# A change to a kernel

A Trainium2 kernel in raw Bass. Each change is traced through the code before it is run; then its result is given, and at the end why.

## The inputs

From the reference program:

~~~python
D_MODEL = 2048
BATCH = 1
SEQ = 256
DEPTH = 1
FOX_HEADS = 8
FOX_HEAD_DIM = 128
FOX_WIDTH = FOX_HEADS * FOX_HEAD_DIM
ATTN_BLOCK = 128
MLSTM_HEADS = 4
MLSTM_QK_DIM = 128
MLSTM_V_DIM = 256
MLSTM_QK_WIDTH = MLSTM_HEADS * MLSTM_QK_DIM
MLSTM_V_WIDTH = MLSTM_HEADS * MLSTM_V_DIM
MLSTM_CONV = 4
MLSTM_CHUNK = 128
MIX_WIDTH = FOX_WIDTH + MLSTM_V_WIDTH
IN_SPLITS = (FOX_WIDTH, FOX_WIDTH, FOX_WIDTH, FOX_HEADS, MLSTM_QK_WIDTH, MLSTM_QK_WIDTH, MLSTM_V_WIDTH, MLSTM_HEADS, MLSTM_HEADS, MLSTM_V_WIDTH)
IN_WIDTH = 3 * FOX_WIDTH + FOX_HEADS + 2 * MLSTM_QK_WIDTH + 2 * MLSTM_V_WIDTH + 2 * MLSTM_HEADS
PEER_HEADS = 8
PEER_KEY_DIM = 256
PEER_N_KEYS = 128
PEER_TOPK = 16
PEER_N_EXPERTS = PEER_N_KEYS * PEER_N_KEYS
PEER_TOKEN_BLOCK = 128
NORM_EPS = 1e-6
MEM_LEN = 256
RMS_EPS = 1e-6
DN_HEAD_DIM = 128
DN_WIDTH = D_MODEL // 2
DN_HEADS = DN_WIDTH // DN_HEAD_DIM
DN_CONV = 4
DN_CHUNK = 64
RW_HEAD_DIM = 64
RW_WIDTH = D_MODEL - DN_WIDTH
RW_DECAY_LORA = 64
def setup_inputs(seed=0):
    out = dict(first_inputs(seed))
    for name, value in second_inputs(seed + 1).items():
        if name != "x":
            out[name + "_2"] = value
    return out
def setup_inputs(seed=0):
    import zlib
    import numpy as np
    out = dict(_drawn_inputs(seed))
    spreads = {}
    factors = {'mlstm_conv_b': 3.554,
     'mlstm_i_bias': 8.0,
     'mix_norm_w_2': 2.85,
     'dn_norm_w_2': 7.809,
     'rw_w2_2': 8.0,
     'rw_a0_2': 3.142,
     'rw_a2_2': 3.395,
     'rw_k_k_2': 4.561,
     'rw_k_a_2': 3.991,
     'rw_ln_w_2': 21.824,
     'rw_ln_b_2': 23.434,
     'xa_norm_w_2': 8.0,
     'mem_norm_w_2': 8.0,
     'ffn_norm_w_2': 12.386,
     'final_norm_w_2': 21.137}
    for name, (base, spread) in spreads.items():
        noise = np.random.default_rng([zlib.crc32(name.encode()), seed]).standard_normal(out[name].shape)
        drawn = base * np.exp(spread * noise) if base else spread * noise
        out[name] = jnp.asarray(drawn.astype(out[name].dtype))
    for name, factor in factors.items():
        out[name] = (out[name] * factor).astype(out[name].dtype)
    return out
~~~

## The kernel

This version passes the check below. Parts that the changes do not touch are left out, as marked.

~~~python
from contextlib import ExitStack
import numpy as np
import concourse.bass as bass
from concourse import mybir
F32 = mybir.dt.float32
F22 = mybir.dt.float32r
U32 = mybir.dt.uint32
I32 = mybir.dt.int32
ALU = mybir.AluOpType
ACT = mybir.ActivationFunctionType
AX = mybir.AxisListType
P = 128
T = 256
NT = T // P
D = 2048
KT = D // P
BLK = 512
EPS = 1e-6
NEG = -1e30
FH, MH, MV = 8, 4, 256
PH, NK, TOPK = 8, 128, 16
EB = NK // 4
FB = 4 * D // BLK
# ... lines 24 to 27 left out
QK_SCALE = float(P) ** -0.5
# ... lines 29 to 35 stand in the diff
    _n += 4 * _groups
UNITS = [("win", 12, 1, 1), ("wout", 4, 1, 0), ("wq", 4, 1, 1), ("peer", 4 * EB, 1, 0), ("dn", 8, 1, 1),
         ("small", 1, 1, 1), ("rw", 6, 1, 1), ("out2", 4, 1, 0), ("xk", 1, 1, 1), ("xv", 1, 1, 1),
         ("xq", 1, 1, 1), ("xo", 4, 1, 0), ("ffn", 4 * FB, 1, 0)]
UNIT0, DVE0, ACT0 = {}, {}, {}
_u, _d, _a = 0, 2, 2
for _name, _units, _dv, _ac in UNITS:
    UNIT0[_name], DVE0[_name], ACT0[_name] = _u, _d, _a
# ... lines 44 to 79 left out
class Own:
    def __init__(self, eng, order):
        self.eng, self.order, self.n = eng, order, {}
    def tell(self, ins, sem):
        self.n[id(sem)] = self.n.get(id(sem), 0) + 1
        ins.then_inc(sem, 1)
    def done(self, ins, sem=None):
        sem = self.order if sem is None else sem
        self.tell(ins, sem)
        self.eng.wait_ge(sem, self.n[id(sem)])
def build(nc, a, out):
    ctx = ExitStack()
    with ctx:
        base = nc.sbuf_base + (-nc.sbuf_base) % 32
        ctx.enter_context(nc.sbuf_tensor("all", [P, 53184 + 8], F32))
        def sb(name, off, cols, dt=F32):
            return nc.alloc_sbuf_tensor_at(name, [P, cols], dt, offset=base + 4 * off)
# ... lines 97 to 101 left out
        X_ = sb("x_res", 0, NT * D)
        ring = [sb(f"ring{i}", 4096 + 2048 * i, 4 * BLK)[:, :].rearrange("p (k n) -> p k n", k=4) for i in range(4)]
        CT = sb("constants", 12288, 3912)
        AR0 = 16200
        AR = sb("arena", AR0, 36984)
        ID, ONES, IOTA, SM = CT[:, 0:128], CT[:, 128:256], CT[:, 256:384], CT[:, 384:704]
        XT_ = sb("x_t", AR0, 2 * KT * T, F22)
        XTB = XT_[:, :].rearrange("p (w k t) -> p w k t", w=2, k=KT)
        XTH_, XTL_ = XT_[:, 0:KT * T], XT_[:, KT * T:2 * KT * T]
# ... lines 111 to 116 stand in the diff
        PQ = ctx.enter_context(nc.psum_tensor("quad", [P, 4, BLK], F32))
        g_dram = nc.dram_tensor("gates_spilled", [NG, P, P * TG], F32, kind="Internal").ap()
        h_dram = nc.dram_tensor("hidden_spilled", [NU, P, 1024], F32, kind="Internal").ap()
        X = X_[:, :].rearrange("p (t d) -> p t d", t=NT)
        XTH, XTL = (x[:, :].rearrange("p (k t) -> p k t", k=KT) for x in (XTH_, XTL_))
# ... lines 122 to 127 left out
        ev = Signals()
# ... lines 129 to 135 left out
        used = ev["weights_used"]
        slot_full = [ev[f"slot_full{i}"] for i in range(4)]
        def av(off, *dims):
            n = int(np.prod(dims))
            assert off + n <= 36984
            v = AR[:, off:off + n]
            if len(dims) == 2:
                v = v.rearrange("p (a b) -> p a b", a=dims[0])
            if len(dims) == 3:
                v = v.rearrange("p (a b c) -> p a b c", a=dims[0], b=dims[1])
            if len(dims) == 4:
                v = v.rearrange("p (a b c d) -> p a b c d", a=dims[0], b=dims[1], c=dims[2])
            return v
# ... lines 149 to 163 left out
        BD = [cv(at + 128 * i, 128) for i in range(7)]
# ... lines 165 to 174 left out
        def col2(name, i=0, n=1):
            return COL2[:, C2[name] + i:C2[name] + i + n]
# ... lines 177 to 247 left out
        YT = av(8192, KT, T)
        LW = av(32816, T + 1)
        LG = av(33073, T + 1)
# ... lines 251 to 270 left out
        J, HH = 4, 8
        W2, A2, G2 = av(12288, 1024), av(13312, 1024), av(14336, 1024)
        GATE = av(15360, J, T)
        BON = av(16384, J, T)
        KRS = av(17408, 2, J, P)
        BKS = av(18432, 2, J, P)
        VTK = av(19456, NT, 512)
# ... lines 278 to 281 left out
        E1 = YT[:, 12:16, :]
# ... lines 283 to 287 left out
        RKV = av(21504, 3, J, T)
# ... lines 289 to 291 left out
        KKN = av(35602, J, T)
        GR = av(21504, 16, 4, P)
# ... lines 294 to 307 stand in the diff
        TURNED = [0, 8, 16, 24, 36, 44, 52]
# ... lines 309 to 315 left out
        def flat(ap):
            n = len(ap.shape)
            if n == 3:
                return ap.rearrange("p a b -> p (a b)")
            if n == 4:
# ... lines 321 to 329 stand in the diff
                    sp.wait_ge(ev[f"final{t}"], c + 1)
                    cols = slice(D // 2 * c, D // 2 * (c + 1))
                    sp.dma_start(out[t * P:(t + 1) * P, cols], X[:, t, cols]).then_inc(ev["stored"], 16)
            sp.wait_ge(ev["stored"], 16 * 2 * NT)
        @block.sync
        def _(sp):
            def slots(name, base, groups, rows=None, width=2048):
                w = a[name]
                def one(i, s, n):
                    if not isinstance(n, int) or n >= 4:
                        sp.wait_ge(ev["split_low"], n - 3)
                    src = w[bass.ds(4 * i + s, 1)].rearrange("a p b -> (a p) b")
                    sp.dma_start(flat(ring[s])[:, 0:width], src).then_inc(slot_full[s], 16)
# ... lines 343 to 439 left out
        def peer_pool(pool):
# ... lines 441 to 457 left out
            pool.dma_start(FNW1, a["fnw1"].partition_broadcast(P)).then_inc(ev["mix2_in"], 16)
            pool.dma_start(MIX2W, a["mix2"].partition_broadcast(P)).then_inc(ev["mix2_in"], 16)
        def stage2_pool(pool, o):
# ... lines 461 to 466 stand in the diff
            o.done(nc.gpsimd.memset(W2[64:P, :], 0.0))
            o.done(nc.gpsimd.memset(A2[0:64, :], 0.0), ev["lora_zero"])
            pool.dma_start(W2[0:64, :], a["w2"]).then_inc(ev["lora_in"], 16)
# ... lines 470 to 484 stand in the diff
            pool.dma_start(FFNW, a["ffnw"].partition_broadcast(P)).then_inc(ev["ffn_w_in"], 16)
# ... lines 486 to 648 left out
        def stage2_act(act, o, half, freed, norm, high, highs):
# ... lines 650 to 699 left out
            act.wait_ge(ev["dve_free"], DVE0["dn"] + 8)
            o.tell(nc.scalar.activation(ZT[:, 0, :], ZT[:, 0, :], ACT.Silu), ev["z_silu"])
            act.wait_ge(used, SLOT0["out2"])
# ... lines 703 to 713 left out
            nc.scalar.activation(DST[:, 8], DST[:, 6], ACT.Exp)
# ... lines 715 to 720 stand in the diff
            for n in range(4):
                act.wait_ge(*nth("a_turned", n + 1))
                o.tell(nc.scalar.copy(flat(AT_)[:, BLK * n:BLK * (n + 1)], PQ[:, n, :]), ev["at_out"])
# ... lines 724 to 733 left out
            o.done(nc.scalar.activation(flat(VT), flat(OD), ACT.Square), ev["od_sq"])
# ... lines 735 to 770 stand in the diff
            highs("xv", 0, (0,))
# ... lines 772 to 813 left out
            def f_squares(j):
                act.wait_ge(ev["dve_free"], DVE0["ffn"] + 4 * FB - 3 + j)
# ... lines 816 to 825 left out
            act.wait_ge(ev["fin_rstd"], 1)
# ... lines 827 to 838 stand in the diff
                    src = PQ[:, b, (j % 2) * T:(j % 2 + 1) * T]
                    if bias:
                        ins = nc.scalar.activation(dst[:, j, :], src, ACT.Sigmoid, bias=col2(bias, J * hf + j))
# ... lines 842 to 849 stand in the diff
                o.tell(nc.scalar.activation(flat(E2)[:, cols], flat(E1)[:, cols], ACT.Exp, scale=-1.0 if n == 1 else 1.0),
# ... lines 851 to 857 stand in the diff
            for m in range(16):
                act.wait_ge(ev["gram_diag"], 16 * hf + m + 1)
# ... lines 860 to 869 stand in the diff
            def half(name, j):
                act.wait_ge(used, SLOT0[name] + 4 * (j + 1))
                return PP[:, (UNIT0[name] + j) % 2, 1, :]
            def freed(ins):
                o.tell(ins, ev["act_free"])
            def high(n, s, w=2048):
                act.wait_ge(slot_full[s], 4 * n + (16 - 4 * s))
                if not isinstance(n, int) or n >= 2:
                    act.wait_ge(used, n - 1)
                nc.scalar.copy(WH[s % 2][:, 0:w], flat(ring[s])[:, 0:w]).then_inc(ev["split_high"], 1)
            def highs(name, j, slots, w=2048):
                for s in slots:
                    high(SLOT0[name] + 4 * j + s, s, w)
# ... lines 883 to 894 left out
            def rows(i, banks, dst=XTH):
                for n in banks:
                    act.wait_ge(ev["turned"], TURNED[i] + n + 1)
                    nc.scalar.copy(dst[:, 4 * (n // 2):4 * (n // 2) + 4, (n % 2) * P:(n % 2 + 1) * P], bank(i, n)
                                   ).then_inc(ev["rows_high"], 1)
# ... lines 900 to 1288 left out
                v.tensor_tensor(Tt[:, m, :], rep(ID, 4), Tt[:, m, :], ALU.subtract).then_inc(ev["inv_new"], 1)
# ... lines 1290 to 1301 left out
        def stage2_dve(dve, o, v, half, freed, norm, turn_out_y, add_pair, low, lows):
# ... lines 1303 to 1440 left out
                o.tell(v.tensor_tensor(OD[:, t, :], OD[:, t, :], ZT[:, t, :], ALU.mult), ev["tp_scaled"])
# ... lines 1442 to 1479 stand in the diff
            diagonal()
            lows("xk", 0, (2, 3))
            lows("xv", 0, (0,))
            rows(5, (0, 1))
            freed(v.tensor_copy(flat(XK[:, 0:2, :]), half("xk", 0)))
# ... lines 1485 to 1491 left out
            freed(v.tensor_copy(XV[:, 0, :], half("xv", 0)))
            lows("xq", 0, (1, 2, 3))
            freed(v.tensor_copy(flat(XQ[:, 0:2, :]), half("xq", 0)))
# ... lines 1495 to 1504 left out
            for nb in range(4):
# ... lines 1506 to 1509 left out
                dve.wait_ge(used, SLOT0["xo"] + nb + 1)
                cols = slice(BLK * nb, BLK * (nb + 1))
                freed(v.tensor_tensor(X[:, :, cols], X[:, :, cols], PP[:, (UNIT0["xo"] + nb) % 2], ALU.add))
# ... lines 1513 to 1520 left out
            o.done(v.reciprocal(RSTD, RS), ev["fin_rstd"])
# ... lines 1522 to 1546 stand in the diff
                for t in range(NT):
                    ins = v.tensor_tensor_scan(CUM[:, j, t * P:(t + 1) * P], ONES, LDX[:, j, t * P:(t + 1) * P], 0.0,
# ... lines 1549 to 1572 stand in the diff
            edge = tiles(CUM)[:, :, 63:64].broadcast_to([P, 8, 64])
# ... lines 1574 to 1594 left out
            for n, (arg, uses) in enumerate(tasks):
# ... lines 1596 to 1599 left out
                dve.wait_ge(ev["decay_exp"], 9 * hf + n + 1)
# ... lines 1601 to 1606 stand in the diff
                dve.wait_ge(ev["gram_mm"], 16 * hf + m + 1)
                o.done(v.tensor_tensor(flat(GR[:, m]), PQ[:, m % 4, :], flat(M4), ALU.mult), ev["gram_diag"])
            def ram(n):
                dve.wait_ge(ev["ram_turned"], 4 * hf + n + 1)
# ... lines 1611 to 1616 stand in the diff
                o.done(v.tensor_scalar(RX, PQ[:, 0, :], -1.0, None, ALU.mult), ev["rx_out"])
# ... lines 1618 to 1625 left out
            y3 = flat(RY).rearrange("p (m d) -> p m d", d=64)
            y23 = flat(RY2).rearrange("p (m d) -> p m d", d=64)
# ... lines 1628 to 1643 stand in the diff
            o.done(v.tensor_tensor(yt, yt, flat(BON), ALU.add))
            o.done(v.tensor_tensor(yt, yt, flat(GATE), ALU.mult), ev["rw_done"])
        @block.vector
        def _(dve):
            o = Own(dve, ev["dve_order"])
            v = nc.vector
            def half(name, j):
                dve.wait_ge(used, SLOT0[name] + 4 * (j + 1))
                return PP[:, (UNIT0[name] + j) % 2, 0, :]
            def freed(ins):
                o.tell(ins, ev["dve_free"])
            def low(n, s, w=2048):
                dve.wait_ge(ev["split_high"], n + 1)
                v.tensor_tensor(WL[s % 2][:, 0:w], flat(ring[s])[:, 0:w], WH[s % 2][:, 0:w].bitcast(F32),
                                ALU.subtract).then_inc(ev["split_low"], 1)
            def lows(name, j, slots, w=2048):
                for s in slots:
                    low(SLOT0[name] + 4 * j + s, s, w)
# ... lines 1662 to 1675 left out
            def rows(i, banks, dst=(XTH, XTL)):
                for n in banks:
                    dve.wait_ge(ev["rows_high"], 8 * i + n + 1)
                    tile = (slice(None), slice(4 * (n // 2), 4 * (n // 2) + 4), slice((n % 2) * P, (n % 2 + 1) * P))
                    ps = PP[:, (n % 4) // 2, n % 2, :] if i == 6 else PQ[:, n % 4, :]
                    o.tell(v.tensor_tensor(dst[1][tile], ps.rearrange("p (n t) -> p n t", n=4), dst[0][tile].bitcast(F32),
                                           ALU.subtract), ev["rows_low"])
            def weigh(name, j, w, dst):
                dve.wait_ge(ev["dve_free"], o.n[id(ev["dve_free"])])
                cols = slice(BLK * j, BLK * (j + 1))
                o.tell(v.tensor_tensor(dst[:, :, cols], X[:, :, cols], rep(w[:, cols], NT), ALU.mult), ev[name])
            def total(done):
                dve.wait_ge(ev["squared"], done)
                o.done(v.tensor_reduce(SS, SQ, AX.X, ALU.add), ev["summed"])
            def diagonal():
                diagonal.n += 1
                dve.wait_ge(ev["norm_root"], diagonal.n)
                o.done(v.reciprocal(RSTD, RS))
                for t in range(NT):
                    ins = v.tensor_scalar(DIAG[:, t, :], ID, RSTD[:, t:t + 1], None, ALU.mult)
                o.done(ins, ev["diag"])
            diagonal.n = 0
            norm = (rows, weigh, total, diagonal)
            def turn_out_y(dst, weight):
                for t in range(NT):
                    for g in range(2):
                        dve.wait_ge(ev["turned"], 32 + 2 * t + g + 1)
# ... lines 1703 to 1710 stand in the diff
                dve.nop().then_inc(ev["dve_free"], 1)
                o.n[id(ev["dve_free"])] = o.n.get(id(ev["dve_free"]), 0) + 1
# ... lines 1713 to 1726 left out
            v.tensor_tensor(WGL[:, :], flat(WG), WGH[:, :].bitcast(F32), ALU.subtract).then_inc(ev["wg_low"], 1)
# ... lines 1728 to 1880 left out
        def passes(mm, out, stat, mov, start, stop):
            mm(out, stat[0], mov[0], start=start, stop=False, skip_group_check=True)
            mm(out, stat[0], mov[1], start=False, stop=False, skip_group_check=True)
            return mm(out, stat[1], mov[0], start=False, stop=stop, skip_group_check=True)
        def weights(s):
            return [w[s % 2][:, :].rearrange("p (k n) -> p k n", k=4) for w in (WH, WL)]
# ... lines 1887 to 1897 left out
        def first_slot(pe, mm, pair, n, s, xt=(XTH, XTL)):
# ... lines 1899 to 1907 left out
        def first_wide(pe, mm, n, before=None, following=None):
# ... lines 1909 to 2025 left out
        def stage2_pe(pe, mm, product, turn, turn_into, turned_rows, ready):
# ... lines 2027 to 2105 left out
            pe.wait_ge(ev["inv_new"], 28)
# ... lines 2107 to 2127 left out
                    pe.wait_ge(ev["o_out"], 1)
# ... lines 2129 to 2141 stand in the diff
                    pe.wait_ge(ev["xa_weighted"], 4)
# ... lines 2143 to 2146 left out
            product("xv", 0, 1, False, (MXH, MXL),
                    following=lambda s: turned_rows(5, XWX, (2 * s + 4, 2 * s + 5)) if s < 2 else None)
            product("xq", 0, 1, True, before=ready(5))
            pe.wait_ge(ev["dve_free"], DVE0["xo"])
            pe.wait_ge(ev["act_free"], ACT0["xo"])
# ... lines 2152 to 2168 left out
            pe.wait_ge(ev["dve_free"], DVE0["ffn"])
            pe.wait_ge(ev["diag"], 6)
# ... lines 2171 to 2176 stand in the diff
            if hf == 0:
                pe.wait_ge(ev["lw_act"], 1)
# ... lines 2179 to 2201 stand in the diff
                    ins = nc.tensor.transpose(PP[:, w, 1, j * P:(j + 1) * P], BKS[:, w, j, :], ID)
# ... lines 2203 to 2209 stand in the diff
                if pair >= 2:
# ... lines 2211 to 2227 left out
            pe.wait_ge(ev["inv_new"], 28 * (hf + 2))
            for t in range(NT):
# ... lines 2230 to 2252 left out
                if t == 0:
                    for j in range(J):
                        c = slice(j * P, (j + 1) * P)
                        mm(PQ[:, 3, c], BKT[:, 0, c], SAB[:, c], start=True, stop=False)
# ... lines 2257 to 2268 stand in the diff
            mm = nc.tensor.matmul
            def nothing(s):
                pass
            def group(name, j, pair, feat, xt=(XTH, XTL), before=nothing, following=nothing):
                for s in range(4):
# ... lines 2274 to 2278 left out
                    pe.wait_ge(ev["split_low"], 4 * j + (SLOT0[name] + s + 1))
                    w = weights(s)
                    for k in range(4):
                        kt = 4 * s + k
                        for t in range(NT):
                            tok = slice(t * P, (t + 1) * P)
                            ins = passes(mm, pair[:, t, :], [x[:, kt, tok] for x in xt],
                                         [x[:, k, :] for x in w], kt == 0, kt == KT - 1)
                    ins.then_inc(used, 1)
                    following(s)
            def product(name, first, n, feat, xt=(XTH, XTL), before=nothing, following=nothing):
                d, ac = [(x[2], x[3]) for x in UNITS if x[0] == name][0]
                def one(j, par):
                    pe.wait_ge(ev["dve_free"], j * d + (DVE0[name] - d))
                    if ac:
                        pe.wait_ge(ev["act_free"], j * ac + (ACT0[name] - ac))
                    group(name, j, PP[:, (UNIT0[name] + par) % 2], feat, xt, before, following)
                if first == 0:
                    pe.wait_ge(ev["dve_free"], DVE0[name])
                    if ac:
                        pe.wait_ge(ev["act_free"], ACT0[name])
                if n % 2 or n == 2:
                    for j in range(first, first + n):
                        one(j, j)
                else:
                    with pe.Fori(0, n // 2, 1) as i:
                        for par in range(2):
                            one(2 * i + (first + par), first + par)
            def turned_rows(i, src, banks):
                for n in banks:
                    if n >= 4:
                        pe.wait_ge(ev["rows_low"], 8 * i + n - 3)
                    ps = PP[:, (n % 4) // 2, n % 2, :] if i == 6 else PQ[:, n % 4, :]
                    for m in range(4):
                        kt = 4 * (n // 2) + m
                        ins = mm(ps[:, m * P:(m + 1) * P], src[:, n % 2, kt * P:(kt + 1) * P], DIAG[:, n % 2, :],
                                 start=True, stop=True)
                    ins.then_inc(ev["turned"], 1)
# ... lines 2317 to 2404 left out
def rows_of(w):
    k, n = w.shape
    return w.reshape(k // BLK, 4, P, n // BLK, BLK).transpose(3, 0, 2, 1, 4).reshape(-1, P, 4 * BLK)
# ... lines 2408 to 2412 left out
def layout(i):
# ... lines 2414 to 2438 left out
    dn, rw = w[:, 0:4 * f + 16], w[:, 4 * f + 16:]
    small = np.concatenate([dn[:, 4 * f:], rw[:, 3 * f:]], 1)
    mu = i["rw_mu_2"][0]
    arrays.update({
        "dn": rows_of(dn[:, 0:4 * f]),
# ... lines 2444 to 2450 stand in the diff
        "f1": rows_of(i["ffn_w1_2"][0]), "f2": second_of(i["ffn_w2_2"][0]),
        "mix2": i["mix_norm_w_2"][0], "memw": i["mem_norm_w_2"][0], "xaw": i["xa_norm_w_2"][0], "ffnw": i["ffn_norm_w_2"][0],
# ... lines 2453 to 2473 left out
~~~

## The check

Each version is built for the chip and then run in the instruction-level simulator with its race detector on. The run must end, and the outputs must be finite and agree with the reference within bounds. A version can fail by a data race, a semaphore race, a deadlock, NaN or inf, wrong values, a read of memory that it has not written, or a refusal by the build. The simulator fills memory that was never written with NaN and refuses most reads of bytes that still belong to an earlier tile.

## Change 1, to the kernel above

~~~diff
--- before.py
+++ after.py
@@ -29,7 +29,7 @@
 RW_EPS = 64e-5
 DECAY = float(np.exp(-0.5))
 STREAM = [("win", 12), ("wout", 4), ("wq", 4), ("peer", 2 * EB), ("dn", 8), ("small", 1), ("rw", 6),
-          ("out2", 4), ("xk", 1), ("xv", 1), ("xq", 1), ("xo", 1), ("ffn", 2 * FB)]
+          ("out2", 2), ("xk", 1), ("xv", 1), ("xq", 1), ("xo", 1), ("ffn", 2 * FB)]
 SLOT0, _n = {}, 0
 for _name, _groups in STREAM:
     SLOT0[_name] = _n
@@ -111,6 +111,10 @@
         WH = [sb(f"w_high{i}", AR0 + 8192 + 2048 * i, 2048, F22) for i in range(2)]
         WL = [sb(f"w_low{i}", AR0 + 12288 + 2048 * i, 2048, F22) for i in range(2)]
         WGH, WGL = half_words("w_gates", AR0 + 31008, 256)
+        OLO = [sb(f"o_low{i}", 4096 + 4096 * i, 2048, F22) for i in range(2)]
+        OHI = [sb(f"o_high{i}", 6144 + 4096 * i, 2048, F22) for i in range(2)]
+        OH1, OL1 = sb("o_first_high", AR0, 2048, F22), sb("o_first_low", AR0 + 4096, 2048, F22)
+        YH, YL = sb("y_high", AR0 + 6144, 2048, F22), sb("y_low", AR0 + 8192, 2048, F22)
         AH = [sb(f"act_high{i}", AR0 + 28672 + 2048 * i, 1024, F22) for i in range(2)]
         AL = [sb(f"act_low{i}", AR0 + 29696 + 2048 * i, 1024, F22) for i in range(2)]
         PP = ctx.enter_context(nc.psum_tensor("pairs", [P, 2, 2, BLK], F32))
@@ -294,14 +298,16 @@
         RAM, RTI, RTT = av(0, 16, P), av(2048, 16, P), av(4096, 16, P)
         RY = av(34578, NT, 512)
         RY2 = av(35602, NT, 512)
-        SAB = av(6144, 512)
-        RST = av(6656, 4, 16)
+        SAB = av(18432, 512)
+        RST = av(36640, 4, 16)
+        KSQ = av(5120, J, T)
         MEMX = av(16384, NT, D)
         MXH, MXL = (x[:, :].rearrange("p (k t) -> p k t", k=KT) for x in half_words("mem_t", AR0 + 20480, KT * T))
         DIAG = av(36728, NT, P)
         NORM1W, NORM2W = av(20480, D), av(22528, D)
         FNW1, MIX2W = av(22528, D), av(20480, D)
         FINW, FFNW = av(32768, D), av(30720, D)
+        MEMW = av(26624, D)
         A1X = av(24600, NT, D)
         XWX = av(28672, NT, D)
         FINX = av(16384, NT, D)
@@ -321,9 +327,21 @@
                 return ap.rearrange("p a b c -> p (a b c)")
             return ap
         def stage2_loads(sp, slots, two_layer):
-            for name, groups in (("dn", 8), ("small", 1), ("rw", 6), ("out2", 4), ("xk", 1), ("xv", 1), ("xq", 1),
-                                 ("xo", 1)):
+            for name, groups in (("dn", 8), ("small", 1), ("rw", 6)):
                 slots(name, SLOT0[name], groups, width=4 * 272 if name == "small" else 2048)
+            sp.wait_ge(ev["split_low"], SLOT0["out2"])
+            for q in range(8):
+                if q >= 2:
+                    sp.wait_ge(ev["o2_used"], q - 1)
+                sp.dma_start(flat(ring[2 * (q % 2)]), a["out2a"][q]).then_inc(ev[f"o2_full{q % 2}"], 16)
+            for s in range(4):
+                sp.wait_ge(ev["o2_used"], 7 + s // 2)
+                sp.dma_start(flat(ring[s]), a["out2"][s]).then_inc(slot_full[s], 16)
+            for s in range(4):
+                sp.wait_ge(ev["split_low"], SLOT0["out2"] + s + 1)
+                sp.dma_start(flat(ring[s]), a["out2"][4 + s]).then_inc(slot_full[s], 16)
+            for name in ("xk", "xv", "xq", "xo"):
+                slots(name, SLOT0[name], 1)
             two_layer("f1", "f2", SLOT0["ffn"], FB)
             for c in range(2):
                 for t in range(NT):
@@ -461,6 +479,12 @@
             pool.wait_ge(ev["norm_root"], 3)
             o.done(nc.gpsimd.memset(LW[:, 0:1], 0.0))
             o.done(nc.gpsimd.memset(LG[:, 0:1], 0.0), ev["pads"])
+            def out_low(q):
+                pool.wait_ge(ev["o2_high"], q + 1)
+                nc.gpsimd.tensor_tensor(OLO[q % 2][:, :], flat(ring[2 * (q % 2)]), OHI[q % 2][:, :].bitcast(F32),
+                                        ALU.subtract).then_inc(ev["o2_low"], 1)
+            out_low(0)
+            out_low(1)
             pool.wait_ge(*nth("at_out", 4))
             inverse_pool(pool, 0, AT_)
             pool.wait_ge(ev["dn_done"], 1)
@@ -470,15 +494,23 @@
             pool.dma_start(A2[64:P, :], a["a2"]).then_inc(ev["lora_in"], 16)
             pool.dma_start(G2, a["g2"]).then_inc(ev["lora_in"], 16)
             for hf in range(2):
+                out_low(4 * hf + 2)
+                out_low(4 * hf + 3)
                 pool.wait_ge(ev["decayed"], hf + 1)
                 pool.wait_ge(ev["gram_out"], 16 * hf + 16)
                 inverse_pool(pool, 1 + hf, GR[:, :, 0, :])
+                if hf == 0:
+                    out_low(4)
+                    out_low(5)
             pool.wait_ge(ev["rw_done"], 2)
             for t in range(NT):
                 pool.dma_start(MEMX[:, t, :], a["mem"][t * P:(t + 1) * P, :]).then_inc(ev["mem_in"], 16)
-            pool.dma_start(FINW, a["memw"].partition_broadcast(P)).then_inc(ev["mem_w_in"], 16)
-            pool.wait_ge(ev["mem_weighted"], 2)
+            pool.dma_start(MEMW, a["memw"].partition_broadcast(P)).then_inc(ev["mem_w_in"], 16)
             pool.dma_start(FINW, a["xaw"].partition_broadcast(P)).then_inc(ev["xa_w_in"], 16)
+            pool.wait_ge(ev["mem_w_in"], 16)
+            pool.wait_ge(ev["squared"], 2 + 8 + 16 + 2)
+            for t in range(NT):
+                o.tell(nc.gpsimd.tensor_tensor(MEMX[:, t, :], MEMX[:, t, :], MEMW, ALU.mult), ev["mem_weighted"])
             pool.wait_ge(ev["xa_weighted"], 4)
             pool.dma_start(FINW, a["fnw"].partition_broadcast(P)).then_inc(ev["fin_w_in"], 16)
             pool.wait_ge(ev["rows_low"], 48)
@@ -715,6 +747,8 @@
             o.tell(nc.scalar.activation(DST[:, 9], DST[:, 9], ACT.Exp), ev["gc_exp"])
             act.wait_ge(*nth("dec_arg", 1))
             o.tell(nc.scalar.activation(flat(DEC), flat(DEC), ACT.Exp), ev["dec_out"])
+            out_high(act, 0)
+            out_high(act, 1)
             for n in range(4):
                 act.wait_ge(*nth("qd_turned", n + 1))
                 o.tell(nc.scalar.copy(flat(ATN)[:, BLK * n:BLK * (n + 1)], PP[:, n // 2, n % 2, :]), ev["atn_out"])
@@ -735,36 +769,33 @@
             act.wait_ge(ev["od_sum"], 1)
             o.tell(nc.scalar.activation(DST[:, 1], DST[:, 0], ACT.Sqrt, scale=1.0 / P, bias=EPSC), ev["od_root"])
             for hf in range(2):
-                rw_act(act, o, hf, half, freed)
+                rw_act(act, o, hf, high)
             act.wait_ge(ev["rw_done"], 2)
-            nc.scalar.copy(XTH_[:, :], flat(YT)).then_inc(ev["yt_high"], 1)
-            act.wait_ge(ev["yt_low"], 1)
+            nc.scalar.copy(XTH[:, 12:16, :], YT[:, 12:16, :]).then_inc(ev["yt_high"], 1)
             def x_squares(j):
                 act.wait_ge(ev["dve_free"], DVE0["out2"] + j + 1)
                 squares(X, block(j), av(34816, NT, BLK), [SQ[:, t, j:j + 1] for t in range(NT)])
-            highs("out2", 0, range(4))
-            highs("out2", 1, (0, 1))
+            highs("out2", 0, (2,))
             roots()
+            act.wait_ge(ev["yt_low"], 2)
+            highs("out2", 0, (3,))
             act.wait_ge(ev["mem_in"], 32)
             squares(MEMX, slice(0, D), av(20480, NT, D), [SS[:, t:t + 1] for t in range(NT)])
             act.wait_ge(ev["squared"], o.n[id(ev["squared"])])
             o.tell(nc.scalar.activation(RS, SS, ACT.Sqrt, scale=1.0 / D, bias=EPSC), ev["norm_root"])
-            highs("out2", 1, (2,))
+            highs("out2", 1, (0,))
             x_squares(0)
-            highs("out2", 1, (3,))
-            highs("out2", 2, (0, 1, 2))
+            highs("out2", 1, (1,))
             rows(4, (0, 1), MXH)
             x_squares(1)
-            highs("out2", 2, (3,))
+            highs("out2", 1, (2,))
             rows(4, (2, 3), MXH)
-            highs("out2", 3, (0,))
+            highs("out2", 1, (3,))
             rows(4, (4, 5), MXH)
-            highs("out2", 3, (1,))
+            x_squares(2)
+            highs("xk", 0, (0,))
             rows(4, (6, 7), MXH)
-            highs("out2", 3, (2,))
-            x_squares(2)
-            highs("out2", 3, (3,))
-            highs("xk", 0, (0, 1))
+            highs("xk", 0, (1,))
             x_squares(3)
             root()
             highs("xk", 0, (2, 3))
@@ -827,12 +858,22 @@
             for c in range(2):
                 cols = slice(D // 2 * c, D // 2 * (c + 1))
                 o.tell(nc.scalar.mul(X[:, 1, cols], FINX[:, 1, cols], RSTD[:, 1:2]), ev["final1"])
-        def rw_act(act, o, hf, half, freed):
+        def out_high(act, q):
+            act.wait_ge(ev[f"o2_full{q % 2}"], 16 * (q // 2 + 1))
+            nc.scalar.copy(OHI[q % 2][:, :], flat(ring[2 * (q % 2)])).then_inc(ev["o2_high"], 1)
+        def rw_act(act, o, hf, high):
             if hf == 0:
+                act.wait_ge(ev["y_out"], 4)
+                nc.scalar.copy(YH[:, :], flat(YT[:, 0:8, :])).then_inc(ev["o2_xh"], 1)
                 act.wait_ge(ev["lw_shift"], 1)
                 nc.scalar.activation(LW[0:64, 0:T], LW[0:64, 0:T], ACT.Tanh)
                 o.tell(nc.scalar.activation(LG[:, 0:T], LG[:, 0:T], ACT.Sigmoid), ev["lw_act"])
             for n, (dst, bias) in enumerate(((LDX, "w0"), (AA, "a0"), (GATE, None))):
+                if n == 2:
+                    if hf == 1:
+                        out_high(act, 6)
+                    act.wait_ge(ev["kk_mm"], hf + 1)
+                    o.tell(nc.scalar.activation(flat(KSQ), PQ[:, 2:4, :].rearrange("p a b -> p (a b)"), ACT.Sqrt), ev["kk_root"])
                 act.wait_ge(ev["lora_mm"], 3 * hf + n + 1)
                 for j in range(J):
                     b = 2 * (n % 2) + j // 2
@@ -842,8 +883,8 @@
                     else:
                         ins = nc.scalar.copy(dst[:, j, :], src)
                 o.tell(ins, ev["lora_out"])
-            act.wait_ge(ev["kk_mm"], hf + 1)
-            o.tell(nc.scalar.activation(flat(E1), PQ[:, 2:4, :].rearrange("p a b -> p (a b)"), ACT.Sqrt), ev["kk_root"])
+            for q in ((2, 3), (7,))[hf]:
+                out_high(act, q)
             for n in range(9):
                 act.wait_ge(ev["decay_arg"], 9 * hf + n + 1)
                 cols = slice(0, 1024) if n < 3 else slice(512 * ((n + 1) % 2), 512 * ((n + 1) % 2 + 1))
@@ -851,7 +892,7 @@
                        ev["decay_exp"])
             for n in range(2):
                 act.wait_ge(ev["rv_turned"], 2 * hf + n + 1)
-                o.tell(nc.scalar.copy(VTK[:, n, :], PP[:, n, 0, :]), ev["rv_tok"])
+                o.tell(nc.scalar.copy(VTK[:, n, :], PQ[:, n, :]), ev["rv_tok"])
             for n in range(2):
                 act.wait_ge(ev["bk_turned"], 2 * hf + n + 1)
                 o.tell(nc.scalar.copy(BKT[:, n, :], PP[:, n, 1, :]), ev["bk_tok"])
@@ -860,10 +901,21 @@
                 o.tell(nc.scalar.copy(GR[0:64, m, :, 64:P], PP[0:64, (m % 4) // 2, m % 2, 0:256].rearrange("p (a t) -> p a t", a=4)),
                        ev["gram_out"])
             inverse_act(act, 1 + hf)
+            if hf == 0:
+                out_high(act, 4)
+                out_high(act, 5)
+            else:
+                act.wait_ge(ev["o2_used"], 8)
+                high(SLOT0["out2"], 0)
+                act.wait_ge(ev["inv_new"], 84)
+                act.wait_ge(slot_full[1], 4 * (SLOT0["out2"] + 1) + 12)
+                nc.scalar.copy(OH1[:, :], flat(ring[1])).then_inc(ev["split_high"], 1)
             act.wait_ge(ev["gn_mean"], hf + 1)
             o.tell(nc.scalar.activation(flat(RY2), flat(RY), ACT.Square), ev["gn_sq"])
             act.wait_ge(ev["gn_sum"], hf + 1)
             o.tell(nc.scalar.activation(RST[:, 1, :], RST[:, 0, :], ACT.Sqrt, scale=1.0 / 64, bias=RWEPSC), ev["gn_root"])
+            if hf == 1:
+                nc.scalar.copy(XTH[:, 8:12, :], YT[:, 8:12, :]).then_inc(ev["yt_high"], 1)
         @block.scalar
         def _(act):
             o = Own(act, ev["act_order"])
@@ -1442,38 +1494,28 @@
             turn_out_y(YT, col2("dnw"))
             o.tell(v.nop(), ev["dn_done"])
             for hf in range(2):
-                rw_dve(dve, o, v, hf, half, freed)
-            dve.wait_ge(ev["yt_high"], 1)
-            o.done(v.tensor_tensor(XTL_[:, :], flat(YT), XTH_[:, :].bitcast(F32), ALU.subtract), ev["yt_low"])
-            lows("out2", 0, range(4))
-            lows("out2", 1, (0,))
-            n0 = o.n[id(ev["dve_free"])]
-            dve.wait_ge(ev["squared"], 2 + 8 + 16 + 2)
-            dve.wait_ge(ev["mem_w_in"], 16)
-            for t in range(NT):
-                o.tell(v.tensor_tensor(MEMX[:, t, :], MEMX[:, t, :], FINW, ALU.mult), ev["mem_weighted"])
-            add_pair("out2", 0)
-            diagonal()
-            lows("out2", 1, (1, 2))
+                rw_dve(dve, o, v, hf, low)
+            dve.wait_ge(ev["yt_high"], 2)
+            o.done(v.tensor_tensor(XTL[:, 12:16, :], YT[:, 12:16, :], XTH[:, 12:16, :].bitcast(F32), ALU.subtract), ev["yt_low"])
+            lows("out2", 0, (2, 3))
+            add_pair("out2", 0, 2)
             dve.wait_ge(ev["xa_w_in"], 16)
             weigh("xa_weighted", 0, FINW, XWX)
+            lows("out2", 1, (0,))
+            diagonal()
+            add_pair("out2", 1, 2)
+            weigh("xa_weighted", 1, FINW, XWX)
+            lows("out2", 1, (1,))
+            rows(4, (0, 1), (MXH, MXL))
+            lows("out2", 1, (2,))
+            rows(4, (2, 3), (MXH, MXL))
+            add_pair("out2", 2, 2)
+            weigh("xa_weighted", 2, FINW, XWX)
             lows("out2", 1, (3,))
-            lows("out2", 2, (0,))
-            add_pair("out2", 1)
-            weigh("xa_weighted", 1, FINW, XWX)
-            lows("out2", 2, (1, 2))
-            rows(4, (0, 1), (MXH, MXL))
-            lows("out2", 2, (3,))
-            rows(4, (2, 3), (MXH, MXL))
-            lows("out2", 3, (0,))
             rows(4, (4, 5), (MXH, MXL))
-            add_pair("out2", 2)
-            lows("out2", 3, (1,))
-            weigh("xa_weighted", 2, FINW, XWX)
+            lows("xk", 0, (0,))
             rows(4, (6, 7), (MXH, MXL))
-            lows("out2", 3, (2, 3))
-            lows("xk", 0, (0,))
-            add_pair("out2", 3)
+            add_pair("out2", 3, 2)
             weigh("xa_weighted", 3, FINW, XWX)
             lows("xk", 0, (1,))
             total(2 + 8 + 16 + 2 + 8)
@@ -1522,25 +1564,38 @@
             for c in range(2):
                 cols = slice(D // 2 * c, D // 2 * (c + 1))
                 o.tell(v.tensor_scalar(X[:, 0, cols], FINX[:, 0, cols], RSTD[:, 0:1], None, ALU.mult), ev["final0"])
-        def rw_dve(dve, o, v, hf, half, freed):
+        def rw_dve(dve, o, v, hf, low):
             def mu(x, c, w):
                 return v.scalar_tensor_tensor(x[0], x[1], c, x[2], ALU.mult, ALU.add)
             RAW = RAWS[hf]
-            o.done(v.memset(RAW[:, :, :, 0:1], 0.0))
-            dve.wait_ge(ev["act_free"], ACT0["out2"])
-            for w in range(3):
+            def shift(w):
                 o.done(v.tensor_tensor(E1, RAW[:, w, :, 0:T], RAW[:, w, :, 1:1 + T], ALU.subtract))
                 for j in range(J):
                     ins = v.scalar_tensor_tensor(RKV[:, w, j, :], E1[:, j, :], col2(("mur", "muk", "muv")[w], J * hf + j),
                                                  RAW[:, w, j, 1:1 + T], ALU.mult, ALU.add)
                 o.done(ins)
+            def out_add(g):
+                dve.wait_ge(ev["o2_used"], 2 * g + 2)
+                cols = slice(BLK * g, BLK * (g + 1))
+                o.tell(v.tensor_tensor(X[:, :, cols], X[:, :, cols], PP[:, g % 2], ALU.add), ev["o2_added"])
             R, K, V = (RKV[:, w] for w in range(3))
+            o.done(v.memset(RAW[:, :, :, 0:1], 0.0))
+            dve.wait_ge(ev["act_free"], ACT0["out2"])
             if hf == 0:
                 for x, c in ((LW, "muw"), (LG, "mug")):
                     o.done(v.tensor_tensor(E1[:, 0, :], x[:, 0:T], x[:, 1:1 + T], ALU.subtract))
                     o.done(v.scalar_tensor_tensor(E1[:, 1, :], E1[:, 0, :], col2(c), x[:, 1:1 + T], ALU.mult, ALU.add))
                     o.done(v.tensor_copy(x[:, 0:T], E1[:, 1, :]))
                 o.tell(v.nop(), ev["lw_shift"])
+                dve.wait_ge(ev["o2_xh"], 1)
+                o.tell(v.tensor_tensor(YL[:, :], flat(YT[:, 0:8, :]), YH[:, :].bitcast(F32), ALU.subtract), ev["o2_xl"])
+            shift(1)
+            for j in range(J):
+                ins = v.tensor_scalar(KKN[:, j, :], K[:, j, :], col2("kk", J * hf + j), None, ALU.mult)
+            o.done(ins)
+            o.done(v.tensor_tensor(KSQ, KKN, KKN, ALU.mult), ev["kk_sq"])
+            shift(0)
+            shift(2)
             dve.wait_ge(ev["lora_out"], 3 * hf + 2)
             o.done(v.tensor_scalar(flat(LDX), flat(LDX), -DECAY, None, ALU.mult))
             for j in range(J):
@@ -1549,24 +1604,19 @@
                                                ALU.mult, ALU.add)
             o.done(ins)
             o.done(v.tensor_tensor(LDX, CUM, LDX, ALU.subtract))
-            for j in range(J):
-                ins = v.tensor_scalar(KKN[:, j, :], K[:, j, :], col2("kk", J * hf + j), None, ALU.mult)
-            o.done(ins)
-            o.done(v.tensor_tensor(E1, KKN, KKN, ALU.mult), ev["kk_sq"])
             dve.wait_ge(ev["kk_root"], hf + 1)
-            o.done(v.tensor_scalar(flat(E1), flat(E1), 1e-12, None, ALU.max))
-            o.done(v.reciprocal(flat(E1), flat(E1)))
-            o.done(v.tensor_tensor(KKN, KKN, E1, ALU.mult))
+            o.done(v.tensor_scalar(flat(KSQ), flat(KSQ), 1e-12, None, ALU.max))
+            o.done(v.reciprocal(flat(KSQ), flat(KSQ)))
+            o.done(v.tensor_tensor(KKN, KKN, KSQ, ALU.mult))
             for j in range(J):
                 ins = v.tensor_scalar(E1[:, j, :], AA[:, j, :], 1.0, col2("ka", J * hf + j), ALU.subtract, ALU.mult)
             o.done(ins)
             o.done(v.scalar_tensor_tensor(flat(K), flat(E1), 1.0, flat(K), ALU.add, ALU.mult))
+            for j in range(J):
+                ins = v.scalar_tensor_tensor(KSQ[:, j, :], R[:, j, :], col2("rk", J * hf + j), K[:, j, :], ALU.mult, ALU.mult)
+            o.done(ins, ev["rk_ready"])
             o.done(v.tensor_tensor(AA, AA, KKN, ALU.mult))
-            for j in range(J):
-                ins = v.scalar_tensor_tensor(E1[:, j, :], R[:, j, :], col2("rk", J * hf + j), K[:, j, :], ALU.mult, ALU.mult)
-            o.done(ins, ev["rk_ready"])
-            dve.wait_ge(ev["bonus_mm"], hf + 1)
-            o.done(v.tensor_tensor(flat(BON), PQ[:, 2:4, :].rearrange("p a b -> p (a b)"), flat(V), ALU.mult))
+            out_add(2 * hf)
             blocks = lambda x: x.rearrange("p j (b s) -> p (j b) s", s=64)
             tiles = lambda x: x.rearrange("p j (t s) -> p (j t) s", s=P)
             mid = blocks(CUM)[:, :, 31:32].broadcast_to([P, 16, 64])
@@ -1601,6 +1651,11 @@
                 for use in uses:
                     ins = use()
                 o.done(ins)
+                if n == 2:
+                    dve.wait_ge(ev["bonus_mm"], hf + 1)
+                    o.done(v.tensor_tensor(flat(BON), PQ[:, 2:4, :].rearrange("p a b -> p (a b)"), flat(V), ALU.mult))
+                if n == 5:
+                    out_add(2 * hf + 1)
             o.tell(v.nop(), ev["decayed"])
             dve.wait_ge(ev["rv_tok"], 2 * hf + 2)
             for m in range(16):
@@ -1611,6 +1666,8 @@
                 o.done(v.tensor_copy(flat(RAM)[:, BLK * n:BLK * (n + 1)], PQ[:, n, :]))
             dve.wait_ge(ev["gram_out"], 16 * hf + 16)
             inverse_dve(dve, o, v, 1 + hf, RAM, GR[:, :, 0, :], RTI, RTT, ram)
+            if hf == 1:
+                low(SLOT0["out2"], 0)
             n = 2 * hf
             for t in range(NT):
                 dve.wait_ge(ev["rx_mm"], n + t + 1)
@@ -1628,16 +1685,23 @@
             o.done(v.tensor_reduce(RST[:, 0, :], y3, AX.X, ALU.add))
             o.done(v.tensor_scalar(RST[:, 0, :], RST[:, 0, :], 1.0 / 64, None, ALU.mult))
             o.done(v.tensor_tensor(y3, y3, bc(RST[:, 0, :], 64), ALU.subtract), ev["gn_mean"])
+            if hf == 1:
+                dve.wait_ge(ev["split_high"], SLOT0["out2"] + 2)
+                v.tensor_tensor(OL1[:, :], flat(ring[1]), OH1[:, :].bitcast(F32), ALU.subtract).then_inc(ev["split_low"], 1)
             dve.wait_ge(ev["gn_sq"], hf + 1)
             o.done(v.tensor_reduce(RST[:, 0, :], y23, AX.X, ALU.add), ev["gn_sum"])
             dve.wait_ge(ev["gn_root"], hf + 1)
             o.done(v.reciprocal(RST[:, 2, :], RST[:, 1, :]))
             o.done(v.tensor_tensor(y3, y3, bc(RST[:, 2, :], 64), ALU.mult), ev["gn_out"])
+            if hf == 1:
+                dve.wait_ge(ev["yt_high"], 1)
+                o.done(v.tensor_tensor(XTL[:, 8:12, :], YT[:, 8:12, :], XTH[:, 8:12, :].bitcast(F32), ALU.subtract),
+                       ev["yt_low"])
             y0 = DH + J * hf
             for t in range(NT):
                 dve.wait_ge(ev["ry_turned"], 2 * hf + t + 1)
                 for j in range(J):
-                    ins = v.tensor_scalar(YT[:, y0 + j, t * P:(t + 1) * P], PP[:, t, 0, j * P:(j + 1) * P],
+                    ins = v.tensor_scalar(YT[:, y0 + j, t * P:(t + 1) * P], PQ[:, t, j * P:(j + 1) * P],
                                           col2("lnw", J * hf + j), col2("lnb", J * hf + j), ALU.mult, ALU.add)
             o.done(ins)
             yt = flat(YT[:, y0:y0 + J, :])
@@ -1703,8 +1767,8 @@
                         o.tell(v.tensor_tensor(dst[:, 4 * g:4 * g + 4, t * P:(t + 1) * P],
                                                PQ[:, g, :].rearrange("p (n t) -> p n t", n=4),
                                                bc(weight.broadcast_to([P, 4]), P), ALU.mult), ev["y_out"])
-            def add_pair(name, j):
-                dve.wait_ge(used, SLOT0[name] + 4 * (j + 1))
+            def add_pair(name, j, slots=4):
+                dve.wait_ge(used, SLOT0[name] + slots * (j + 1))
                 cols = slice(BLK * j, BLK * (j + 1))
                 freed(v.tensor_tensor(X[:, :, cols], X[:, :, cols], PP[:, (UNIT0[name] + j) % 2], ALU.add))
             for _ in range(2):
@@ -2129,13 +2193,26 @@
             turn(8, OD, 2)
             for hf in range(2):
                 rw_pe(pe, mm, product, hf)
-            pe.wait_ge(ev["yt_low"], 1)
-            product("out2", 0, 1, False)
-            product("out2", 1, 1, False)
-            pe.wait_ge(ev["diag"], 4)
-            pe.wait_ge(ev["mem_weighted"], 2)
-            product("out2", 2, 1, False, following=lambda s: turned_rows(4, MEMX, (2 * s, 2 * s + 1)))
-            product("out2", 3, 1, False)
+            for i in range(8):
+                j, s = i // 2, i % 2
+                if s == 0:
+                    pe.wait_ge(ev["dve_free"], DVE0["out2"] + max(j - 1, 0))
+                if j == 0:
+                    pe.wait_ge(ev["yt_low"], s + 1)
+                pe.wait_ge(ev["split_low"], SLOT0["out2"] + i + 1)
+                w = [x[:, :].rearrange("p (k n) -> p k n", k=4) for x in (OH1, OL1)] if i == 1 else weights(i)
+                for k in range(4):
+                    kt = 8 + 4 * s + k
+                    for t in range(NT):
+                        tok = slice(t * P, (t + 1) * P)
+                        ins = passes(mm, PP[:, (UNIT0["out2"] + j) % 2, t, :], [XTH[:, kt, tok], XTL[:, kt, tok]],
+                                     [x[:, k, :] for x in w], s == 0 and k == 0, s == 1 and k == 3)
+                ins.then_inc(used, 1)
+                if i == 3:
+                    pe.wait_ge(ev["diag"], 4)
+                    pe.wait_ge(ev["mem_weighted"], 2)
+                if 3 <= i < 7:
+                    turned_rows(4, MEMX, (2 * i - 6, 2 * i - 5))
             def x_first(s):
                 if s == 2:
                     pe.wait_ge(ev["diag"], 5)
@@ -2171,6 +2248,19 @@
             pe.wait_ge(ev["ffn_weighted"], 4)
             turned_rows(6, SCN, range(4))
             two_pe(pe, mm, "ffn", FB, ready(6), lambda s: turned_rows(6, SCN, range(4, 8)) if s == 0 else None)
+        def out_slot(pe, mm, q):
+            g, b = q // 2, q % 2
+            if b == 0 and g >= 2:
+                pe.wait_ge(ev["o2_added"], g - 1)
+            pe.wait_ge(ev["o2_low"], q + 1)
+            w = [x[q % 2][:, :].rearrange("p (k n) -> p k n", k=4) for x in (OHI, OLO)]
+            y = [x[:, :].rearrange("p (k t) -> p k t", k=8) for x in (YH, YL)]
+            for k in range(4):
+                for t in range(NT):
+                    tok = slice(t * P, (t + 1) * P)
+                    ins = passes(mm, PP[:, g % 2, t, :], [x[:, 4 * b + k, tok] for x in y], [x[:, k, :] for x in w],
+                                 b == 0 and k == 0, b == 1 and k == 3)
+            ins.then_inc(ev["o2_used"], 1)
         def rw_pe(pe, mm, product, hf):
             if hf == 1:
                 pe.wait_ge(ev["rw_done"], 1)
@@ -2179,23 +2269,35 @@
                 pe.wait_ge(ev["lw_shift"], 1)
                 pe.wait_ge(ev["lora_in"], 48)
                 pe.wait_ge(ev["lora_zero"], 1)
-            for n, (w, x) in enumerate(((W2, LW), (A2, LW), (G2, LG))):
-                if n == 2:
-                    pe.wait_ge(ev["lora_out"], 3 * hf + 1)
+            def lora(n, w, x):
                 for j in range(J):
                     c = J * hf + j
                     ins = mm(PQ[:, 2 * (n % 2) + j // 2, (j % 2) * T:(j % 2 + 1) * T], w[:, c * P:(c + 1) * P], x[:, 0:T],
                              start=True, stop=True)
                 ins.then_inc(ev["lora_mm"], 1)
-            for e, done in (("kk_sq", "kk_mm"), ("rk_ready", "bonus_mm")):
+            def head_sums(e, done):
                 pe.wait_ge(ev[e], hf + 1)
                 for n in range(2):
-                    ins = mm(PQ[:, 2 + n, :], BD[6], flat(E1)[:, BLK * n:BLK * (n + 1)], start=True, stop=True)
+                    ins = mm(PQ[:, 2 + n, :], BD[6], flat(KSQ)[:, BLK * n:BLK * (n + 1)], start=True, stop=True)
                 ins.then_inc(ev[done], 1)
+            lora(0, W2, LW)
+            lora(1, A2, LW)
+            if hf == 0:
+                pe.wait_ge(ev["o2_xl"], 1)
+            out_slot(pe, mm, (0, 5)[hf])
+            pe.wait_ge(ev["lora_out"], 3 * hf + 2)
+            head_sums("kk_sq", "kk_mm")
+            lora(2, G2, LG)
+            for q in ((1, 2), (6,))[hf]:
+                out_slot(pe, mm, q)
+            head_sums("rk_ready", "bonus_mm")
+            out_slot(pe, mm, (3, 7)[hf])
+            pe.wait_ge(ev["lora_out"], 3 * hf + 3)
             for t in range(NT):
                 for j in range(J):
-                    ins = nc.tensor.transpose(PP[:, t, 0, j * P:(j + 1) * P], RKV[:, 2, j, t * P:(t + 1) * P], ID)
+                    ins = nc.tensor.transpose(PQ[:, t, j * P:(j + 1) * P], RKV[:, 2, j, t * P:(t + 1) * P], ID)
                 ins.then_inc(ev["rv_turned"], 1)
+            pe.wait_ge(ev["o2_added"], 2 * hf + 2)
             pe.wait_ge(ev["decayed"], hf + 1)
             for w in range(2):
                 for j in range(J):
@@ -2203,7 +2305,6 @@
                 ins.then_inc(ev["bk_turned"], 1)
             pe.wait_ge(ev["rv_tok"], 2 * hf + 2)
             pe.wait_ge(ev["bk_tok"], 2 * hf + 2)
-            pe.wait_ge(ev["lora_out"], 3 * hf + 3)
             both = [slice(0, 64), slice(64, P)]
             for pair in range(8):
                 t, j, m0 = pair // 4, pair % 4, 2 * pair
@@ -2257,12 +2358,13 @@
                         ins = mm(PQ[:, 3, c], BKT[:, 1, c], VTK[:, 0, c], start=False, stop=True)
                     ins.then_inc(ev["rs_mm"], 1)
                     pe.wait_ge(ev["ry_out"], n)
+            if hf == 0:
+                out_slot(pe, mm, 4)
             pe.wait_ge(ev["gn_out"], hf + 1)
             for t in range(NT):
                 for j in range(J):
-                    ins = nc.tensor.transpose(PP[:, t, 0, j * P:(j + 1) * P], RY[:, t, j * P:(j + 1) * P], ID)
+                    ins = nc.tensor.transpose(PQ[:, t, j * P:(j + 1) * P], RY[:, t, j * P:(j + 1) * P], ID)
                 ins.then_inc(ev["ry_turned"], 1)
-            pe.wait_ge(ev["rw_done"], hf + 1)
         @block.tensor
         def _(pe):
             o = Own(pe, ev["pe_order"])
@@ -2444,7 +2546,8 @@
         "small": small.reshape(4, 4, P, 272).transpose(0, 2, 1, 3).reshape(4, P, 4 * 272),
         "rw": rows_of(np.concatenate([rw[:, f * n + BLK * h:f * n + BLK * (h + 1)] for h in range(2) for n in range(3)], 1)),
         "w2": i["rw_w2_2"][0], "a2": i["rw_a2_2"][0], "g2": i["rw_g2_2"][0],
-        "out2": rows_of(i["w_out_2"][0]),
+        "out2a": rows_of(i["w_out_2"][0]).reshape(4, 4, P, -1)[:, 0:2].reshape(8, P, -1),
+        "out2": rows_of(i["w_out_2"][0]).reshape(4, 4, P, -1)[:, 2:4].reshape(8, P, -1),
         "mem": i["mem_2"][0],
         "xk": rows_of(i["xa_wk_2"][0]), "xv": rows_of(i["xa_wv_2"][0]), "xq": rows_of(i["xa_wq_2"][0]),
         "xo": second_of(i["xa_wo_2"][0]),
~~~

### Trace

1. Hunks in order.
 - `STREAM`: out2 goes from 4 groups to 2 (8 slots).
 - New views: `OLO`, `OHI`, `OH1`, `OL1`, `YH`, `YL`.
 - `SAB` and `RST` move; `KSQ` and `MEMW` are new.
 - SP: eight `out2a` loads, then eight `out2` loads.
 - Pool: `out_low`; `MEMX` is weighted on Pool.
 - ACT: `out_high`, `YH`, `OH1`, split `yt_high`; `VTK` is read from PQ.
 - DVE: reordered shifts, `out_add`, `OL1`, split `yt_low`.
 - PE: `out_slot` q=0..7 inside `rw_pe`, then an eight-step out2 loop; `rv_turned` and `ry_turned` move to PQ.
 - Layout: `out2a` and `out2`.

2. Do `OLO`/`OHI` overwrite live bytes? `OLO[0]` is 4096..6144, which is ring0, and `OHI[0]` is ring1; `OLO[1]`/`OHI[1]` are ring2/ring3. Loads go to `ring[2 * (q % 2)]`, ACT copies the high part to the neighbouring slot, and Pool subtracts in place. The first load waits `split_low >= SLOT0["out2"]`, so every earlier ring read is over. Load q waits `o2_used >= q-1`: q=2 waits 1, q=7 waits 6, so product q-2 is finished. ACT's copy waits `o2_full{q%2}` at 16*(q//2+1), which carries the same order. Two outstanding loads use different semaphores. The aliasing is consistent.

3. The handover to ordinary slots: ring0 and ring1 wait `o2_used` 7 (q=6 done), ring2 and ring3 wait 8. The second four wait `split_low` SLOT0+1..+4. The first xk load has n=SLOT0+8 and waits SLOT0+5, slot 4's low part. `OH1` waits `4*(SLOT0+1)+12`, that is 4*SLOT0+16, the value `high` gives for n=SLOT0+1, s=1. Counts agree.

4. Arena overlaps. XTH is 0..4096, XTL 4096..8192, YT 8192..12288 (the bytes of WH), WL 12288..16384. `YH` is 6144..8192; `YL` is 8192..10240, exactly YT rows 0:8, written in place after `o2_xh`. Old `SAB`/`RST` at 6144 and 6656 would hit `YH`; the moves clear that. `SAB` at 18432 lies on BKS, whose transposes are consumed through `bk_tok` before the gram work that leads to SAB. `RST` 36640..36704 fits between KKN's end at 36626 and DIAG at 36728.

5. `KSQ` 5120..6144 lies in RTT (4096..6144). Does RTT get written while KSQ is live? `bonus_mm` is awaited at task n=2, before `decayed`, and the inverse follows `decayed`. For hf=1 PE's RTT reads precede `rw_done` 1 in the dependency chain. Closed.

6. Second-half overlays. `OH1` 0..2048 lies on RAM and waits `inv_new` 84, the threshold PE itself uses, `28 * (hf + 2)`. The inverse body is left out; RAM enters the printed lines only through `ram` and `inverse_dve`. `OL1` on RTT is written after `gn_mean`, when the y products have been evacuated. `XTH[:, 8:12]` on RTI follows `gn_sum`. `XTL[:, 8:12]` overwrites `YH` at 6144..7168, but DVE has passed `out_add(3)`, waiting `o2_used` 8. `high(SLOT0["out2"], 0)` overwrites `YL` after `o2_used` 8. Slot 3 overwrites YT rows 8:16 through WH[1] only after `yt_low` 2. WL[0] covers W2/A2, whose products DVE saw through `lora_out`.

7. PSUM banks. `out_slot` g=0 uses PP[0], g=1 PP[1]. PE waits `o2_added` 2*hf+2 before `bk_turned` and the gram work enter PP. Slot 4 opens a group in PP[0] at the end of hf=0; `ry_turned` now goes to PQ and lora uses PQ, so slot 5 accumulates into PP[0] undisturbed. The Trainium skill says a `first_mm` clears only its own bank's bits, so groups in other banks do no harm. One doubt: could the last hf=0 y product sit in PP[0] unread? Printed users at that stage (`RX`, the state sums) are PQ banks; the y lines are left out.

8. PQ reuse. lora(2) writes banks 0,1 after `lora_out` 3hf+2; kk sums write 2,3 after the same wait; bonus writes them after `rk_ready`, which follows `kk_root`. `rv_turned` uses 0,1 after `lora_out` 3hf+3. Gram waits `rv_tok`, and `decayed` implies BON was read. For the hf=1 tail, MEMX turns into PQ wait `diag` 4, later on DVE than the `ry_turned` reads. The removed `rw_done` wait is thus covered.

9. Cycle search, hf=0. ACT gives `o2_high` 1,2 after `dec_out`; Pool waits for them before the DN inverse, which needed the later `at_out` anyway. PE slot 0 needs `o2_xl`. ACT waits `kk_mm` before the third lora copy, and PE issues kk sums before lora(2). `out_high` 2 needs used 1 and `out_high` 3 needs used 2, both earlier on PE than the bonus. `out_add(0)` needs used 2, after DVE issues `rk_ready`. `out_add(1)` needs used 4, slot 3 following the bonus that DVE drains only at n=2; n=5 is later, so no cycle.

10. hf=1: `out_high` 6 needs used 5 (slot 4, end of hf=0). Slot 5 needs Pool's `out_low(5)`, given after the first rw inverse. `out_high` 7 needs used 6. Slot 6 waits `o2_added` 2, already given. It advances.

11. Out2 tail. UNIT0["out2"] is 163, so j=0 uses PP[1], j=1 PP[0]; j=2 waits one add. Step i=3 needs `split_low` +4, then `diag` 4, which DVE gives after low +4 (the fifth). High +4 needs used +3: satisfied. High +7 needs used +6 from i=5, whose low +5 precedes it. Last: xk slot 0 needs used +7 from i=6; rows 6,7 wait `rows_low` 35, 36, met by rows 2,3. It drains.

12. Pool weighting: `MEMW` 26624..28672 lies in MXL (24576..28672), but MXL is written only after turns that wait `mem_weighted` 2. Squares finish before the multiply through `squared` 28. All operands are SBUF, legal for GpSimd.

13. Values: q=2g+b pairs `out2a` rows with YT rows 4b+k; i=2j+s pairs `out2` with kt=8+4s+k. Each X block gets both halves. `KKN` is now written before `shift(0)` and `shift(2)` read RAW; RAW's offset is left out, so an overlap cannot be shown.

14. The riskiest access is slot 5 continuing PP[0] across the half boundary, closed by the PQ move of `ry_turned` and the `o2_added` wait. Nothing printed fails; the forecast is a pass, with the hidden RAW and y placements as residue.

Verdict before the run: it passes the check (chance of passing: 77 in 100).

### Result

The version passed the check. It also gave the right result on a Trainium2 chip.

## Why change 1 passed

A near version failed with a data race:

~~~text
RaceCondition: Single-core race (core 0)
READ(arena_55) without proper synchronization with prior op WRITE(arena_55) which is DVE instruction #1817, but this READ is only synchronized with DVE instructions through #1816.
Prior Instruction I-6019 : DVE TensorTensor wait:S[turned]>=35 out=[dt.float32@arena_55_set+8320:[[36984, 128], [256, 4], [1, 128]]] in=[dt.float32@quad_set:[[2048, 128], [1, 512]], dt.float32@constants_54_set+1464:[[3912, 128], [0, 4], [0, 128]]] op=AluOpType.mult  update:S[y_out]++1
[cut]
~~~

From that version to this one:

~~~diff
--- before.py
+++ after.py
@@ -864,5 +864,5 @@
         def rw_act(act, o, hf, high):
             if hf == 0:
-                act.wait_ge(ev["dn_done"], 1)
+                act.wait_ge(ev["y_out"], 4)
                 nc.scalar.copy(YH[:, :], flat(YT[:, 0:8, :])).then_inc(ev["o2_xh"], 1)
                 act.wait_ge(ev["lw_shift"], 1)
~~~

The place that could most easily break is the new ACT read in `rw_act`: `nc.scalar.copy(YH[:, :], flat(YT[:, 0:8, :]))`. `turn_out_y` writes those rows in four DVE multiplies (t = 0, 1; g = 0, 1), each told to `y_out`. `act.wait_ge(ev["y_out"], 4)` therefore waits on all four writes themselves.

The near version differs only in `act.wait_ge(ev["dn_done"], 1)`, and `dn_done` is raised by `o.tell(v.nop(), ev["dn_done"])`. The deciding rule is in the Trainium skill's PSUM page: a nop runs on the sequencer, which waits for earlier instructions to be dispatched, not completed, so an increment on it is no completion signal.

The message fits. The unsynchronised write is DVE #1817, with `turned` >= 35 = 32 + 2·1 + 0 + 1 and output at 8320 = 8192 + 128: the t = 1, g = 0 multiply, third of four. The READ is ordered only through #1816. The message as cut does not name the reading instruction; it is likely the `YH` copy, the only reader whose wait differs. A chip run of the near version is not run.

The trace in hindsight. The forecast was right, but the trace missed the riskiest access. Step 4 came nearest: it treats "`YL` is 8192..10240, exactly YT rows 0:8, written in place after `o2_xh`", yet no step asks what orders the `YH` copy behind the `YT` writes, and `y_out` is never tested. Step 14 names slot 5 in PP[0] as the riskiest access instead.

The recounted figures hold: UNIT0["out2"] 163, `squared` 28, `rows_low` 35 and 36, `used` +7 for xk slot 0, KKN's end at 36626.

Steps 6, 7 and 13 leaned on left-out lines (the inverse body, the y products, RAW's offset). The pass settles those doubts for this version in the simulator; the chip run gave the right result.

To carry over. When a change adds a reader on another engine, check that its wait covers the completion of all the writing instructions, and does not rest on an increment on a trailing nop before which the writing engine has neither waited for those writes nor drained.
